# A change to a kernel

A Trainium2 kernel in raw Bass. Each change is traced through the code before it is run; then its result is given, and at the end why.

## The inputs

From the reference program:

~~~python
D_MODEL = 1024
BATCH = 1
SEQ = 512
DEPTH = 1
DEC_BATCH = 8
DEC_SEQ = 4
PAST_LEN = 4096
PAGE_SIZE = 128
MIX_WIDTH = D_MODEL
GROUP_W = MIX_WIDTH // 4
D_FF = 2816
NORM_EPS = 1e-6
A_CONV = 3
A_COLS = 3 * GROUP_W
B_CONV = 31
B_LN_EPS = 1e-5
B_COLS = 2 * GROUP_W
C_HEAD = 64
C_HEADS = GROUP_W // C_HEAD
C_DECAY_LORA = 32
C_A_LORA = 32
C_V_LORA = 16
C_G_LORA = 64
C_GN_EPS = 64e-5
C_COLS = 3 * GROUP_W + C_DECAY_LORA + C_A_LORA + C_G_LORA
POOL_WINDOWS = (2, 4, 8, 16)
POOL_GROUPS = len(POOL_WINDOWS)
POOL_GW = GROUP_W // POOL_GROUPS
POOL_BUF = max(POOL_WINDOWS) - 1
D_COLS = GROUP_W
IN_COLS = A_COLS + B_COLS + C_COLS + D_COLS
kernel_name = 'hymba_style_conv_rwkv7_pool_macaron_decoder_step'
~~~

The reference program's inputs, by name, type and shape:

~~~text
x_prompt: float32 [1, 512, 1024]
x_sample: float32 [8, 4, 1024]
state_conv_a: float32 [1, 8, 2, 256]
state_conv_b: float32 [1, 8, 30, 256]
state_shift_c: float32 [1, 8, 896]
state_wkv_c: float32 [1, 8, 4, 64, 64]
state_pool_d: float32 [1, 8, 15, 256]
ffn1_pre_g: float32 [1, 1024]
ffn1_post_g: float32 [1, 1024]
ffn1_w_gate: float32 [1, 1024, 2816]
ffn1_w_up: float32 [1, 1024, 2816]
ffn1_w_down: float32 [1, 2816, 1024]
mix_pre_g: float32 [1, 1024]
mix_post_g: float32 [1, 1024]
w_in: float32 [1, 1024, 2432]
w_out: float32 [1, 1024, 1024]
a_conv_w: float32 [1, 3, 256]
b_conv_w: float32 [1, 31, 256]
b_conv_b: float32 [1, 256]
b_ln_g: float32 [1, 256]
b_ln_b: float32 [1, 256]
c_mu: float32 [1, 896]
c_w0: float32 [1, 256]
c_w2: float32 [1, 32, 256]
c_a0: float32 [1, 256]
c_a2: float32 [1, 32, 256]
c_g2: float32 [1, 64, 256]
c_v0: float32 [0, 256]
c_v1: float32 [0, 256, 16]
c_v2: float32 [0, 16, 256]
c_k_k: float32 [1, 256]
c_k_a: float32 [1, 256]
c_r_k: float32 [1, 4, 64]
c_ln_g: float32 [1, 256]
c_ln_b: float32 [1, 256]
d_w: float32 [1, 4, 64, 64]
d_scale: float32 [1, 256]
ffn2_pre_g: float32 [1, 1024]
ffn2_post_g: float32 [1, 1024]
ffn2_w_gate: float32 [1, 1024, 2816]
ffn2_w_up: float32 [1, 1024, 2816]
ffn2_w_down: float32 [1, 2816, 1024]
~~~

## The kernel

This version passes the check below. Parts that the changes do not touch are left out, as marked.

~~~python
import numpy as np
from contextlib import ExitStack
import concourse.bass as bass
from concourse import mybir
F32 = mybir.dt.float32
F32R = mybir.dt.float32r
ALU = mybir.AluOpType
ACT = mybir.ActivationFunctionType
MUL, ADD, SUB = ALU.mult, ALU.add, ALU.subtract
P = 128
D = 1024
KD = D // P
# ... lines 13 to 20 stand in the diff
G = 256
C = 64
NC_ = NP_ // C
# ... lines 24 to 26 left out
CONVB = 31
LORA, K0, K1, R0, R1, V0, V1, DD0, DD1, BV0, BV1, BG0, BG1, AC0, AC1, AH0, AH1, AB0, AB1 = range(19)
IN_TILES = (16, 12, 13, 10, 11, 14, 15, 17, 18, 6, 7, 8, 9, 4, 5, 0, 1, 2, 3)
NIN = len(IN_TILES)
C_TILE = (6, 2, 3, 0, 1, 4, 5)
# ... lines 32 to 46 left out
LORAW = 256
# ... lines 48 to 81 left out
def program(nc, a, o):
    with ExitStack() as ctx:
        sems = {}
        def S(name):
            if name not in sems:
                sems[name] = ctx.enter_context(nc.semaphore(name))
            return sems[name]
        def sb(name, shape, dt=F32):
# ... lines 90 to 96 stand in the diff
        con = sb("con", [NCON])
        par = sb("par", [NPAR])
        lora_w = sb("lora_w", [LORAW])
        dwbd = sb("dwbd", [2, P])
        onemka = sb("onemka", [2])
        rb = sb("rb", [N])
        st = sb("st", [3, 24])
# ... lines 104 to 107 left out
        def at(space, name, shape, dt=F32, offset=None):
            size = 4 * int(np.prod(shape))
            off = spots[space] if offset is None else offset
            if offset is None:
                spots[space] += size + 31 & ~31
# ... lines 113 to 119 stand in the diff
        tb = tb3[:, 0:2]
        sq3 = at("ffn", "sq3", [2, 3, N])
        rbp = at("ffn", "rbp", [N])
        mixf = at("mix", "mixf", [KD, N])
        ar = at("mix", "ar", [2, 2, N])
        bt = at("mix", "bt", [2, N])
        kt = at("mix", "kt", [2, N])
        bhkh = at("mix", "bhkh", [4, N])
        bh, kh = bhkh[:, 1::-1], bhkh[:, 2:4]
        v = at("mix", "v", [2, N])
        gg = at("mix", "gg", [2, N])
        bo = at("mix", "bo", [2, N])
        pend = at("mix", "pend", [2, 16])
        ya, yb, yd = mixf[:, 0:2, :], mixf[:, 2:4, :], mixf[:, 6:8, :]
# ... lines 134 to 138 left out
        lo, lo2 = lor[:, 0], lor[:, 1]
# ... lines 140 to 186 left out
        qs0 = at("xl", "qs0", [2, 2, NS])
        qex1 = at("xl", "qex1", [NB * C])
        qex2 = at("xl", "qex2", [NB * C])
        assert spots["xl"] <= XH + (KD + 6) * 4 * N
# ... lines 191 to 205 stand in the diff
        FFN2 = MIX0 + NIN + KD + 1
        assert FFN_UNITS % 4 == 0 and FFN2 % 4 == 0
        SKIP = MIX0 + NIN
        def load(sp, u0, i, s, src, k):
            sp.wait_ge(S("w_lo"), i * 4 + (u0 + s + 1))
            sp.dma_start(raw[:, s % RAW, 0:k, :].rearrange("p k n -> p (k n)"), src).then_inc(S(f"w_full{s % RAW}"), 16)
        def split_hi(act, u0, i, s, k, skip=0):
            loads = (u0 + s) // RAW + 1 - (SKIP % RAW == s % RAW and u0 + s > SKIP)
            act.wait_ge(S(f"w_full{s % RAW}"), i * 32 + 16 * loads)
            act.wait_ge(S("unit_done"), i * 4 + (u0 + s + 1))
            act.activation(wh[:, s % 4, 0:k, :], raw[:, s % RAW, 0:k, :], ACT.Copy
                           ).then_inc(S("w_hi"), 1 + skip)
        def split_lo(dve, u0, i, s, k, skip=0):
            dve.wait_ge(S("w_hi"), i * 4 + (u0 + s + 1))
            dve.tensor_tensor(wl[:, s % 4, 0:k, :], raw[:, s % RAW, 0:k, :], wh[:, s % 4, 0:k, :].bitcast(F32), SUB
                              ).then_inc(S("w_lo"), 1 + skip)
        def split_ready(pe, u0, i, s):
# ... lines 223 to 243 stand in the diff
                m = pe.matmul(ps[:, 6, t:t + 1], a3[:, 0, window(t)], ones[:, 0:1], start=True, stop=True)
            m.then_inc(S("n_sum"), 1)
        def spread_root_pe(pe):
# ... lines 247 to 254 stand in the diff
            act.wait_ge(S("n_first"), 1)
# ... lines 256 to 262 stand in the diff
            dve.wait_ge(S("n_root"), 1)
# ... lines 264 to 270 stand in the diff
            return 1 + 4 * (n // 2) + (2 * h + second if n < 5 else h)
        def half_sums_pe(pe, n, h, second):
            pe.wait_ge(S("n_ssq"), mark(n, h, second) + 1)
            for i, a_ in enumerate((1, 2) if second else (0,)):
                for j in range(3):
                    m = pe.matmul(ps[:, 2 * second + h, 3 * i + j:3 * i + j + 1], a3[:, a_, window(3 * h + j)], ones[:, 0:1],
                                  start=True, stop=True)
            m.then_inc(S("n_sum"), 1)
        def half_spread_pe(pe, n, h, second):
# ... lines 280 to 286 stand in the diff
        def half_root_act(act, n, h, second):
            if second:
                act.wait_ge(S("h_square"), 10 * (n // 2) + 5 * h + 5)
                act.activation(st2[:, 2, trio(h)], st2[:, 0, trio(h)], ACT.Sqrt, scale=1.0 / D, bias=C_("eps", 1)).then_inc(S("n_root"), 1)
            elif n == 3:
                act.wait_ge(S("n_sum"), mark(n, h) + 1)
                act.activation(st[:, 1, trio(h)], ps[:, h, 0:3], ACT.Sqrt, scale=1.0 / D, bias=C_("eps", 1)).then_inc(S("n_root"), 1)
            else:
                act.wait_ge(S("h_var"), 2 * (n // 4) + h + 1)
# ... lines 296 to 302 stand in the diff
                return
            dve.wait_ge(S("n_sum"), mark(n, h) + 1)
            dve.wait_ge(S("n_late"), 1 if n == 1 else 2 + h)
            dve.scalar_tensor_tensor(st[:, 0, trio(h)], ps[:, h, 0:3], 1.0 / D, st[:, 0, 8 + 3 * h:11 + 3 * h], MUL, ADD
                                     ).then_inc(S("h_var"), 1)
        def half_rec_dve(dve, n, h, second):
            root = st2[:, 2, trio(h)] if second else st[:, 1, trio(h)]
            dve.wait_ge(S("n_root"), mark(n, h, second) + 1)
            if second and n == 3:
                dve.scalar_tensor_tensor(st[:, 0, 8 + 3 * h:11 + 3 * h], root, 1e-6, root, MUL, MUL).then_inc(S("n_late"), 1)
            dve.reciprocal((st2[:, 3] if second else st[:, 2])[:, trio(h)], root).then_inc(S("n_rec"), 1)
        def square_dve(dve, n, h):
# ... lines 315 to 319 left out
            dve.scalar_tensor_tensor(u, ps[:, 2 + h, 3:6], c, r, MUL, MUL).then_inc(S("h_square"), 1)
            dve.wait_ge(S("h_square"), b + 1)
            dve.scalar_tensor_tensor(u, ps[:, 2 + h, 0:3], 2.0, u, MUL, ADD).then_inc(S("h_square"), 1)
# ... lines 323 to 330 left out
        def squares_act(act, n, k, src, gain=None):
# ... lines 332 to 394 left out
        def update_dve(dve, n, h, k):
            c = part_of(h)
            dve.wait_ge(S("n_rb"), mark(n, h) + 1)
            dve.scalar_tensor_tensor(tb[:, k % 2, c], f[:, k, c], par_(f"g{n}", k), rbp[:, c], MUL, MUL).then_inc(S("h_t"), 1)
        def add_dve(dve, n, h, k):
            c = part_of(h)
            dve.wait_ge(S("h_t"), row(n, h, k) + 1 - KD)
            dve.tensor_tensor(x[:, k, c], x[:, k, c], tb[:, k % 2, c], ADD).then_inc(S("h_x_new"), 1)
        def high_act(act, n, h, k):
            c = part_of(h)
            act.wait_ge(S("h_x_new"), row(n, h, k) + 1 - KD)
            act.activation(xh[:, k, c], x[:, k, c], ACT.Copy, scale=par_(f"g{n + 1}", k)).then_inc(S("n_xh"), 1)
# ... lines 407 to 411 left out
        def rows_dve(dve, n, h, first, last):
            for k in range(first, last):
                update_dve(dve, n, h, k)
                if k:
                    low_dve(dve, n, h, k - 1)
# ... lines 417 to 429 stand in the diff
            if n < 5:
                half_sums_pe(pe, n, 0, 1)
            second(5, 0, 2)
            half_spread_pe(pe, n, 0, 0)
            second(5, 2, 8).then_inc(S("unit_done"), 1)
            second(6, 0, 8).then_inc(S("unit_done"), 1)
            if n < 5:
                half_spread_pe(pe, n, 0, 1)
            second(7, 0, 8).then_inc(S("unit_done"), 1)
        def ramp_pe(pe, n, u):
            def come(h, j):
                pe.wait_ge(S("n_xl"), row(n, h, j) + 1)
            pe.wait_ge(S("n_rb"), mark(n, 0, 1) + 1)
            for j in range(KD):
                come(0, j)
# ... lines 445 to 451 stand in the diff
                    half_sums_pe(pe, n, 1, 1)
# ... lines 453 to 470 stand in the diff
                half_squares_act(act, n, 0, d)
# ... lines 472 to 537 left out
        def final_dve(dve, leave_half):
            def some(first, last):
                for k in range(first, last):
                    final_update(0, k)
                    dve.wait_ge(S("h_t"), row(5, 0, k) + 1 - KD)
# ... lines 543 to 549 stand in the diff
                half_squares_dve(dve, 5, 0, d)
# ... lines 551 to 577 left out
        def final_pool(pool):
            for k in BY_POOL:
                pool.wait_ge(S("h_t"), row(5, 1, k) + 1 - KD)
                pool.tensor_tensor(x[:, k, part_of(1)], x[:, k, part_of(1)], tb3[:, k % 3, part_of(1)], ADD).then_inc(S("y_pool"), 1)
        def ffn_sp(sp, q, u0, begun=0):
# ... lines 583 to 592 left out
        def ffn_pe(pe, q, u0, n):
            u, dn = u0, 0
            def input_ready(j):
                pe.wait_ge(S("n_xl"), j + 1)
            for s in range(0 if q else 4):
                split_ready(pe, u, 0, s)
# ... lines 599 to 609 stand in the diff
            for g, (f0, nf) in enumerate(GROUPS):
                with pe.Fori(0 if g else 1, nf // 2) as i:
                    for s in range(4):
# ... lines 613 to 619 stand in the diff
                def down_free(d):
                    pe.wait_ge(S(f"d_out{q}"), dn + d + 1)
                if g == 2:
                    for s in range(4):
# ... lines 624 to 639 stand in the diff
        def silu_act(act, q, i, f0, s):
            act.wait_ge(S(f"gate{q}"), i * 2 + (f0 + s + 1))
            act.activation(silu[:, s % 2], silu[:, s % 2], ACT.Silu).then_inc(S(f"silu{q}"), 1)
        def hidden_dve(dve, q, u, i, f0, s):
            unit_done(dve, u, i, 2 * s)
            dve.wait_ge(S(f"h_mul{q}"), i * 2 + (f0 + s + 1))
            if q:
# ... lines 647 to 657 stand in the diff
            one = "p a n -> p (a n)"
            dve.tensor_copy(hh[:, j].rearrange(one), h32[:, s % 2]).then_inc(S(f"h_hi{q}"), 1)
            dve.wait_ge(S(f"h_hi{q}"), i * 2 + (f0 + s + 1))
            dve.tensor_tensor(hl[:, j].rearrange(one), h32[:, s % 2], hh[:, j].rearrange(one).bitcast(F32), SUB
                              ).then_inc(S(f"h_lo{q}"), 1)
        def down_dve(dve, q, u, g, d, n):
            if g == 2 and d >= 2:
# ... lines 665 to 674 stand in the diff
        def down_act(act, q, g, d, n):
            if g == 2:
                act.wait_ge(S(f"d_out{q}"), 4 + 2 * KD + d + 1)
# ... lines 678 to 716 left out
        def ffn_dve(dve, q, u0, n):
# ... lines 718 to 754 left out
            def leave_half(h, d):
                if h:
                    unit_done(dve, u - KD, 0, d)
                else:
# ... lines 759 to 765 stand in the diff
                hand_over_dve(dve, n, u, leave_half)
        def in_pair(m):
            return m if m < 4 else m % 2
        OUT_D, OUT_A = 5, 4
        OUT0 = NIN + 1
        def in_out(eng, m):
            eng.wait_ge(S("in_dve"), m + 1)
        def steps(t, at_, pad):
            return t[..., at_:at_ + NB * (pad + NT)].rearrange("p (b c) -> p b c", c=pad + NT)[:, :, pad:]
        def comp(t):
# ... lines 776 to 783 stand in the diff
            def __call__(self, ins):
# ... lines 785 to 827 left out
        wide = tmp2[:, 1, 0:NB // 2 * NT * CONVB].rearrange("p (b t k) -> p b t k", b=NB // 2, k=CONVB)
# ... lines 829 to 905 left out
        def side(name):
            return 1 if name in TURNS[1] else 0
        def bank(name, p):
            return ps[:, 2 * (1 - side(name)) + p]
        def left(pe, name, p):
# ... lines 911 to 937 left out
        def rows(c):
# ... lines 939 to 941 left out
        def wkv_pe(pe, t, s):
# ... lines 943 to 978 left out
            if s == 1:
                b = [job(h) for h in range(2)]
                for p in range(2):
                    for c in range(2):
                        at_ = (2 * p + 1 - c) * P
# ... lines 984 to 1072 left out
        yc = ar[:, :, 0, :]
        def chain_act(act, t, hop):
# ... lines 1075 to 1084 left out
            if hop in ("s0", "s1"):
# ... lines 1086 to 1088 left out
                for h in range(2):
                    dst = sst[hp[h], ch % 2, :, C * h:C * h + C] if ch < NC_ - 1 else sfin[hp[h]]
# ... lines 1091 to 1153 left out
        def q_pe(pe, step):
# ... lines 1155 to 1234 left out
            if step == "b_mean":
# ... lines 1236 to 1238 left out
                pe.wait_ge(S("wide"), 10)
                for n in range(2):
# ... lines 1241 to 1247 stand in the diff
                pe.wait_ge(S("b_sq"), 2)
                freed(pe, ("b", 1), 0)
# ... lines 1250 to 1261 left out
        def q_act(act, step):
            if step == "b_silu":
                for p in range(2):
                    act.wait_ge(S("b_norm"), p + 1)
                    act.activation(yb[:, p], yb[:, p], ACT.Silu, bias=par_("bn", p)).then_inc(S("b_y"), 1)
# ... lines 1267 to 1312 left out
        def q_dve(dve, step):
# ... lines 1314 to 1317 left out
            for p in range(2):
# ... lines 1319 to 1342 left out
                if step == "q9":
                    wait_q(dve, 9, p)
                    dve.wait_ge(S("q3"), p + 1)
                    dve.tensor_tensor(yc[:, p, DT], bank(("q", 9), p)[:, 0:NS], qs0[:, p, 1], ADD).then_inc(S("q9"), 1)
# ... lines 1347 to 1352 left out
            if step == "b_root":
                dve.wait_ge(S("b_spread"), 1)
                for p in range(2):
                    g = par_("bg", p)
                    dve.scalar_tensor_tensor(yb[:, p, 0:NP_], bank(("b", 2), 0), g, yb[:, p, 0:NP_], MUL, MUL)
                    dve.scalar_tensor_tensor(yb[:, p, DT], bank(("b", 2), 1)[:, 0:NS], g, yb[:, p, DT], MUL, MUL).then_inc(S("b_norm"), 1)
# ... lines 1359 to 1365 stand in the diff
        Y_ORDER = (0, 1, 6, 7, 2, 3, 4, 5)
        y32 = (ya[:, 0], ya[:, 1], yb[:, 0], yb[:, 1], mixf[:, 4], mixf[:, 5], yd[:, 0], yd[:, 1])
        def split_y_hi(act, n):
            act.activation(xh[:, Y_ORDER[n]], y32[Y_ORDER[n]], ACT.Copy).then_inc(S("y_hi"), 1)
        def split_y_lo(dve, n):
            dve.wait_ge(S("y_hi"), n + 1)
# ... lines 1372 to 1383 stand in the diff
                    for p in range(2):
                        pe.wait_ge(S("lo2"), 1)
# ... lines 1386 to 1393 stand in the diff
                    pe.wait_ge(S("kk_sq"), 2)
                    for p in range(2):
# ... lines 1396 to 1399 left out
                if m == 8:
                    pe.wait_ge(S("kk_rec"), 1)
                    pe.wait_ge(S("lora_out"), 6)
                    for p in range(2):
                        spread_pe(pe, 4 + 2 * p, 5 + 2 * p, p).then_inc(S("kk_spread"), 1)
                if m == 10:
                    for p in range(2):
# ... lines 1407 to 1420 stand in the diff
            for t, s in STAGES:
                wkv_pe(pe, t, s)
# ... lines 1423 to 1425 left out
            ad, b_, late = Y_ORDER[:4], Y_ORDER[4:6], Y_ORDER[6:]
# ... lines 1427 to 1433 stand in the diff
            part(0, ad[0:1])
            chain_pe(pe, 3, "u0")
# ... lines 1436 to 1445 left out
            split_ready(pe, MIX0, 0, OUT0 + 1)
            part(1, ad[0:1])
            pe.wait_ge(S("y_out"), 4)
# ... lines 1449 to 1455 stand in the diff
            for p in range(2):
# ... lines 1457 to 1463 left out
                spread_pe(pe, 4 + 2 * p, 5 + 2 * p, p).then_inc(S("c_spread"), 1)
# ... lines 1465 to 1477 stand in the diff
                for h in range(2):
                    c = (p * 5 + t) * 2 + h
                    last = pe.matmul(out[C * h:C * h + C], st[:, 2, c:c + 1].to_broadcast([P, C]), right, start=True, stop=True)
            return last
        def mixer_act(act):
            for m in range(3, NIN + 2):
# ... lines 1484 to 1488 left out
                if m - 2 in (BG0, BG1):
                    in_out(act, m - 2)
                    act.activation(yb[:, m - 2 - BG0], yb[:, m - 2 - BG0], ACT.Sigmoid).then_inc(S("b_gate"), 1)
# ... lines 1492 to 1498 stand in the diff
                    act.activation(lo2[64:P], lo[64:P], ACT.Sigmoid).then_inc(S("lo2"), 1)
# ... lines 1500 to 1514 stand in the diff
                if m == 8:
                    act.wait_ge(S("kk_max"), 1)
                    act.activation(st[:, 1, 0:20], st[:, 0, 0:20], ACT.Sqrt).then_inc(S("kk_root"), 1)
                if m in (9, 10):
# ... lines 1519 to 1524 left out
                    act.activation(kh[:, p], kh[:, p], ACT.Exp, scale=-CD).then_inc(S("exps"), 1)
                    act.wait_ge(S("exps"), 2 * p + 1)
                    act.activation(ll[:, p], ll[:, p], ACT.Exp, scale=-CD).then_inc(S("exps"), 1)
# ... lines 1528 to 1555 left out
        def mixer_dve(dve):
# ... lines 1557 to 1579 left out
            def shifted(n):
                j, w = C_TILE[n], n % 2
                dst = {LORA: lo, K0: kp[:, 0], K1: kp[:, 1], R0: ar[:, 0, 1], R1: ar[:, 1, 1], V0: v[:, 0], V1: v[:, 1]}[n]
# ... lines 1583 to 1593 left out
            def pool_means():
                dve.wait_ge(S("pool_d"), 4)
                for g in range(4):
                    i, rows = g // 2, slice(64 * (g % 2), 64 * (g % 2) + 64)
# ... lines 1598 to 1608 left out
            def leave(n):
                unit_done(dve, MIX0, 0, n)
                if n <= V1:
                    parts = pieces(pc[:, C_TILE[n]], n, 513, 1)
                elif n in (BV0, BV1):
                    parts = pieces(zb[:, n - BV0], n, 542, 30)
                elif n in (AC0, AC1):
                    parts = pieces(ub[:, n - AC0], n, 514, 2)
                elif n in (DD0, DD1):
                    dve.wait_ge(S("pads"), 3)
                    parts = pieces(db[:, n - DD0], n, 527, 15)
                elif n in (AH0, AH1):
                    parts = pieces(ub[:, n - AH0], n, 514, 2)
                    in_out(dve, AC0 + n - AH0)
                    for dst, src, r in parts:
                        last = dve.tensor_tensor(dst, dst, src, MUL)
# ... lines 1625 to 1635 stand in the diff
            dve.wait_ge(S("n_rb"), 5)
            for m in range(2, NIN + 2):
# ... lines 1638 to 1688 left out
                if m == 8:
                    for p in range(2):
                        dve.wait_ge(S("lora_out"), 4)
# ... lines 1692 to 1694 left out
                        dve.scalar_tensor_tensor(bo[:, p], ar[:, p, 1], par_("rk", p), kp[:, p], MUL, MUL).then_inc(S("rk"), 1)
                    dve.wait_ge(S("kk_sum"), 1)
                    dve.tensor_scalar(st[:, 0, 0:20], ps[:, 4, 0:20], 1e-24, None, ALU.max).then_inc(S("kk_max"), 1)
                    dve.wait_ge(S("kk_root"), 1)
                    dve.reciprocal(st[:, 2, 0:20], st[:, 1, 0:20]).then_inc(S("kk_rec"), 1)
                if m == 10:
                    for p in range(2):
                        dve.wait_ge(S("kk_spread"), p + 1)
                        dve.tensor_tensor(ar[:, p, 0, 0:NP_], ps[:, 4 + 2 * p], ar[:, p, 0, 0:NP_], MUL)
                        dve.tensor_tensor(ar[:, p, 0, DT], ps[:, 5 + 2 * p, 0:NS], ar[:, p, 0, DT], MUL).then_inc(S("kk"), 1)
                        dve.wait_ge(S("kk"), p + 1)
                        do(dve.scalar_tensor_tensor(bh[:, p], ar[:, p, 0], -1.0, bh[:, p], MUL, MUL))
# ... lines 1707 to 1713 stand in the diff
                        dve.tensor_tensor(ar[:, p, 1], ar[:, p, 1], ll[:, p], MUL)
                        do(dve.tensor_tensor(ar[:, p, 0], ar[:, p, 0], bt[:, p], MUL))
# ... lines 1716 to 1735 left out
                q_dve(dve, BESIDE.get((t, s), "none"))
# ... lines 1737 to 1743 stand in the diff
                split_y_lo(dve, n)
            for p in range(2):
                g = par_("cg", p)
                dve.wait_ge(S("c_spread"), p + 1)
                dve.scalar_tensor_tensor(yc[:, p, 0:NP_], ps[:, 4 + 2 * p], g, yc[:, p, 0:NP_], MUL, MUL)
                dve.scalar_tensor_tensor(yc[:, p, DT], ps[:, 5 + 2 * p, 0:NS], g, yc[:, p, DT], MUL, MUL).then_inc(S("c_norm"), 1)
                dve.wait_ge(S("c_norm"), p + 1)
                do(dve.scalar_tensor_tensor(mixf[:, 4 + p], yc[:, p], par_("cb", p), bo[:, p], ADD, ADD))
                dve.tensor_tensor(mixf[:, 4 + p], mixf[:, 4 + p], gg[:, p], MUL).then_inc(S("c_y"), 1)
            for n in (6, 7):
                split_y_lo(dve, n)
            for m in range(4):
                if m == 2:
                    split_lo(dve, MIX0, 0, OUT0 + 4 + m, KD)
# ... lines 1758 to 1764 stand in the diff
                    split_lo(dve, MIX0, 0, OUT0 + 4 + m, KD)
            squares_dve(dve, 3, 3)
            def leave_half(h, d):
                if h:
# ... lines 1769 to 1775 stand in the diff
            load(sp, 0, 0, 0, a["w_gu0"][0], KD)
# ... lines 1777 to 1784 left out
            for k in range(KD):
                sp.wait_ge(S("y_first"), k + 1)
                sp.dma_start(o["y"][:, k, part_of(0)], x[:, k, part_of(0)]).then_inc(S("out"), 16)
            for k in range(KD):
# ... lines 1789 to 1792 left out
                sp.dma_start(o["y"][:, k, part_of(1)], x[:, k, part_of(1)]).then_inc(S("out"), 16)
# ... lines 1794 to 1796 left out
            pe.sem_inc(S("unit_done"), SPL)
# ... lines 1798 to 1847 left out
def pack(inp):
    i = {k: np.asarray(v) for k, v in inp.items()}
    one = {k: v[0] for k, v in i.items() if v.shape[0] == 1}
# ... lines 1851 to 1856 left out
        for g, (f0, nf) in enumerate(GROUPS):
# ... lines 1858 to 1860 left out
    rows = {"g0": "ffn1_pre_g", "g1": "ffn1_post_g", "g2": "mix_pre_g", "g3": "mix_post_g", "g4": "ffn2_pre_g",
# ... lines 1862 to 1883 left out
def unpack(r):
    y = r["y"].transpose(1, 0, 2).reshape(D, N).T
    out = [y[:NP_].reshape(1, NP_, D), y[NP_:].reshape(NB, NT, D)]
    def rows(v, n):
# ... lines 1888 to 1906 left out
~~~

## The check

Each version is built for the chip and then run in the instruction-level simulator with its race detector on. The run must end, and the outputs must be finite and agree with the reference within bounds. A version can fail by a data race, a semaphore race, a deadlock, NaN or inf, wrong values, a read of memory that it has not written, or a refusal by the build. The simulator fills memory that was never written with NaN and refuses most reads of bytes that still belong to an earlier tile. The race detector takes semaphore waits and drains, with what follows from them, as order. Queue order serves between TensorE's matmuls and transposes, except in the row-tile case below; on another engine it does not order a compute instruction's write after an earlier compute instruction's read, whatever the distance. It also counts as data races, when nothing orders them, two engines on one PSUM bank and 32-partition quadrant, reads included; two matmuls from different row tiles of one tiling mode into one bank and quadrant; and two Pool instructions in which different Q7 cores both read or both write the same 16 partitions, the cores being counted from each operand's start partition. A wait on an engine's compute instruction covers its earlier compute instructions. Most reads of SBUF or PSUM bytes last written under another tensor's name are refused, padding included.

## Change 1, to the kernel above

~~~diff
--- before.py
+++ after.py
@@ -13,8 +13,8 @@
 NP_, NB, NT = 512, 8, 4
 NS = NB * NT
 N = NP_ + NS
-H = N // 2
-HP = NP_ - H
+H = 256
+WIDE = (H, N - H)
 F = 2816
 FT = F // P
 GROUPS = ((0, 6), (6, 8), (14, 8))
@@ -90,7 +90,8 @@
             return ctx.enter_context(nc.sbuf_tensor(name, [P] + shape, dt))
         x = sb("x", [KD, N])
         XH = nc.sbuf_base + 31 & ~31
-        xh, xl = sb("xh", [KD, N], F32R), sb("xl", [KD, N], F32R)
+        xhl = sb("xhl", [2, KD, N], F32R)
+        xh, xl = xhl[:, 0], xhl[:, 1]
         RAW, SPL = 2, 4
         raw = sb("raw", [RAW, KD, P])
         wh, wl = sb("wh", [SPL, KD, P], F32R), sb("wl", [SPL, KD, P], F32R)
@@ -113,7 +114,8 @@
             assert off + size <= END, (name, off + size, END)
             return nc.alloc_sbuf_tensor_at(name, [P] + shape, dt, offset=off)
         f = at("ffn", "f", [KD, N])
-        hh, hl = at("ffn", "hh", [8, N], F32R), at("ffn", "hl", [8, N], F32R)
+        hhl = at("ffn", "hhl", [2, 8, N], F32R)
+        hh, hl = hhl[:, 0], hhl[:, 1]
         silu = at("ffn", "silu", [2, N])
         h32 = at("ffn", "h32", [2, N])
         tb3 = at("ffn", "tb3", [3, N])
@@ -191,15 +193,15 @@
         ex = (qex0, qex1, qex2, tmp2[:, 0, 0:NB * C])
         ps = ctx.enter_context(nc.psum_tensor("ps", [P, 8, 512], F32))
         def pair(n):
-            return ps[:, 2 * n:2 * n + 2, 0:H]
+            return ps[:, 2 * n:2 * n + 2].rearrange("p a b -> p (a b)")[:, 512 - H:512 - H + N]
+        def part_out(n, h):
+            return ps[:, 2 * n + 1, 0:N - H] if h else ps[:, 2 * n, 512 - H:512]
         def C_(name, n=P, k=0, rows=P):
             return con[0:rows, CCOL[name] + k:CCOL[name] + k + n]
         def par_(name, k):
             return par[:, PCOL[name] + k:PCOL[name] + k + 1]
         ident, ones, hb = C_("ident"), C_("ones"), C_("hb")
         hsel = hb.rearrange("p (h c) -> p h c", h=2)[:, :, 0]
-        def halves(t):
-            return t.rearrange("p (a b) -> p a b", a=2)
         block = ctx.enter_context(nc.Block())
         FFN_UNITS = sum(2 * nf + KD for _, nf in GROUPS)
         MIX0 = FFN_UNITS
@@ -223,21 +225,23 @@
             pe.wait_ge(S("w_lo"), i * 4 + (u0 + s + 1 + RAW))
         def unit_done(eng, u0, i, s):
             eng.wait_ge(S("unit_done"), i * 4 + (u0 + s + 1 + SPL))
-        def product(pe, out, s, order, right_h, right_l, before=None, opens=True, closes=True, parts=(0, 1)):
+        def product(pe, n, s, order, right, before=None, opens=True, closes=True, parts=(0, 1)):
             for j in order:
                 if before:
                     before(j)
-                for left, right in ((wh, right_h), (wh, right_l), (wl, right_h)):
-                    first, final = left is wh and right is right_h, left is wl
-                    for n in parts:
-                        last = pe.matmul(out[:, n], left[:, s, j], right[:, j, n * H:n * H + H], start=first and opens and j == order[0],
-                                         stop=final and closes and j == order[-1])
+                first, final = opens and j == order[0], closes and j == order[-1]
+                big, small = right[:, 0, j], right[:, 1, j]
+                for left, moving in ((wh, big), (wh, small), (wl, big)):
+                    start, stop = first and left is wh and moving is big, final and left is wl
+                    for h in parts:
+                        last = pe.matmul(part_out(n, h), left[:, s, j], moving[:, part_of(h)], start=start, stop=stop)
             return last
         def tok(t):
             return slice(128 * t, 128 * t + 128) if t < 4 else slice(N - 128, N)
         def window(t):
             n, j = divmod(t, 3)
-            return slice(n * H + (0, P, H - P)[j], n * H + (0, P, H - P)[j] + P)
+            first = n * H + (0, P, WIDE[n] - P)[j]
+            return slice(first, first + P)
         def sums_pe(pe):
             pe.wait_ge(S("n_ssq"), 1)
             for t in range(6):
@@ -247,8 +251,10 @@
             pe.wait_ge(S("n_rec"), 1)
             for t in range(6):
                 k, j = divmod(t, 3)
-                wide = P if j < 2 else H - 2 * P
-                last = pe.matmul(ps[:, 6 + k, P * j:P * j + wide], st[:, 2, t:t + 1].to_broadcast([P, P]),
+                wide = P if j < 2 else WIDE[k] - 2 * P
+                if not wide:
+                    continue
+                last = pe.matmul(part_out(3, k)[:, P * j:P * j + wide], st[:, 2, t:t + 1].to_broadcast([P, P]),
                                  ident[:, P - wide:P], start=True, stop=True)
             last.then_inc(S("n_spread"), 1)
         def root_act(act):
@@ -256,7 +262,7 @@
             act.activation(st[:, 1, 0:6], st2[:, 0, 0:6], ACT.Sqrt, scale=1.0 / D, bias=C_("eps", 1)).then_inc(S("n_root"), 1)
         def rb_act(act):
             act.wait_ge(S("n_spread"), 1)
-            act.activation(halves(rb[:]), pair(3), ACT.Copy).then_inc(S("n_rb"), 1)
+            act.activation(rb[:], pair(3), ACT.Copy).then_inc(S("n_rb"), 1)
         def stats_dve(dve):
             dve.wait_ge(S("n_sum"), 1)
             dve.tensor_copy(st2[:, 0, 0:6], ps[:, 6, 0:6]).then_inc(S("n_first"), 1)
@@ -264,7 +270,7 @@
             dve.scalar_tensor_tensor(st[:, 0, 8:14], st[:, 1, 0:6], 1e-6, st[:, 1, 0:6], MUL, MUL).then_inc(S("n_late"), 1)
             dve.reciprocal(st[:, 2, 0:6], st[:, 1, 0:6]).then_inc(S("n_rec"), 1)
         def part_of(h):
-            return slice(H * h, H * h + H)
+            return slice(H, N) if h else slice(0, H)
         def trio(h):
             return slice(3 * h, 3 * h + 3)
         def mark(n, h, second=0):
@@ -280,7 +286,9 @@
             pe.wait_ge(S("n_rec"), mark(n, h, second) + 1)
             src = st2[:, 3] if second else st[:, 2]
             for j in range(3):
-                wide = P if j < 2 else H - 2 * P
+                wide = P if j < 2 else WIDE[h] - 2 * P
+                if not wide:
+                    continue
                 last = pe.matmul(ps[:, 4 + 2 * second + h, P * j:P * j + wide],
                                  src[:, 3 * h + j:3 * h + j + 1].to_broadcast([P, P]), ident[:, P - wide:P], start=True, stop=True)
             last.then_inc(S("n_spread"), 1)
@@ -296,7 +304,7 @@
                 act.activation(st[:, 1, trio(h)], st[:, 0, trio(h)], ACT.Sqrt, scale=4.0 if n == 5 else 1.0).then_inc(S("n_root"), 1)
         def half_rb_act(act, n, h, second):
             act.wait_ge(S("n_spread"), mark(n, h, second) + 1)
-            act.activation((rb if second else rbp)[:, part_of(h)], ps[:, 4 + 2 * second + h, 0:H], ACT.Copy,
+            act.activation((rb if second else rbp)[:, part_of(h)], ps[:, 4 + 2 * second + h, 0:WIDE[h]], ACT.Copy,
                            scale=0.5 if n == 1 and not second else 1.0).then_inc(S("n_rb"), 1)
         def var_dve(dve, n, h):
             if n == 3:
@@ -417,13 +425,13 @@
                 add_dve(dve, n, h, k)
             if last == KD:
                 low_dve(dve, n, h, KD - 1)
-        def last_units_pe(pe, n, u0, first, order, right_h, right_l, free):
+        def last_units_pe(pe, n, u0, first, order, right, free):
             for d in range(4, KD):
                 split_ready(pe, u0, 0, first + d)
                 free(d)
-                product(pe, pair(d - 4), d - 4, order, right_h, right_l, parts=(0,)).then_inc(S("half_done"), 1)
+                product(pe, d - 4, d - 4, order, right, parts=(0,)).then_inc(S("half_done"), 1)
             def second(d, lo, hi):
-                return product(pe, pair(d - 4), d - 4, order[lo:hi], right_h, right_l, opens=lo == 0, closes=hi == KD, parts=(1,))
+                return product(pe, d - 4, d - 4, order[lo:hi], right, opens=lo == 0, closes=hi == KD, parts=(1,))
             second(4, 0, 5)
             half_sums_pe(pe, n, 0, 0)
             second(4, 5, 8).then_inc(S("unit_done"), 1)
@@ -445,7 +453,7 @@
                 for s in range(3):
                     if j == 0:
                         split_ready(pe, u, 0, s)
-                    product(pe, pair(s), s, (j,), xh, xl, opens=j == 0, closes=j == KD - 1, parts=(0,))
+                    product(pe, s, s, (j,), xhl, opens=j == 0, closes=j == KD - 1, parts=(0,))
                 if j == 2:
                     half_sums_pe(pe, n, 1, 0)
                 if j == 3:
@@ -453,18 +461,18 @@
                     half_spread_pe(pe, n, 1, 0)
                 if j == 4:
                     split_ready(pe, u, 0, 3)
-                    product(pe, pair(3), 3, range(5), xh, xl, closes=False, parts=(0,))
+                    product(pe, 3, 3, range(5), xhl, closes=False, parts=(0,))
                 if j > 4:
-                    product(pe, pair(3), 3, (j,), xh, xl, opens=False, closes=j == KD - 1, parts=(0,))
+                    product(pe, 3, 3, (j,), xhl, opens=False, closes=j == KD - 1, parts=(0,))
                 if j == 5:
                     half_spread_pe(pe, n, 1, 1)
             pe.wait_ge(S("n_rb"), mark(n, 1, 1) + 1)
             for j in range(KD - 2):
                 come(1, j)
                 for s in range(4):
-                    product(pe, pair(s), s, (j,), xh, xl, opens=j == 0, closes=False, parts=(1,))
+                    product(pe, s, s, (j,), xhl, opens=j == 0, closes=False, parts=(1,))
             for s in range(4):
-                product(pe, pair(s), s, (KD - 2, KD - 1), xh, xl, None if s else lambda j: come(1, j), opens=False, parts=(1,)
+                product(pe, s, s, (KD - 2, KD - 1), xhl, None if s else lambda j: come(1, j), opens=False, parts=(1,)
                         ).then_inc(S("unit_done"), 1)
         def hand_over_act(act, n, u):
             for d in range(4, KD):
@@ -543,7 +551,7 @@
                     dve.tensor_tensor(x[:, k, part_of(0)], x[:, k, part_of(0)], tb3[:, k % 3, part_of(0)], ADD).then_inc(S("y_first"), 1)
             def final_update(h, k):
                 dve.wait_ge(S("n_spread"), mark(5, h) + 1)
-                dve.scalar_tensor_tensor(tb3[:, k % 3, part_of(h)], f[:, k, part_of(h)], par_("g5", k), ps[:, 4 + h, 0:H], MUL, MUL
+                dve.scalar_tensor_tensor(tb3[:, k % 3, part_of(h)], f[:, k, part_of(h)], par_("g5", k), ps[:, 4 + h, 0:WIDE[h]], MUL, MUL
                                          ).then_inc(S("h_t"), 1)
             for d in range(4, KD):
                 leave_half(0, d)
@@ -599,11 +607,11 @@
                 if s == 3:
                     pe.wait_ge(S("n_rb"), 1)
                 if s == 2:
-                    product(pe, pair(s), s, range(KD // 2), xh, xl, closes=False)
+                    product(pe, s, s, range(KD // 2), xhl, closes=False)
                     spread_root_pe(pe)
-                    product(pe, pair(s), s, range(KD // 2, KD), xh, xl, opens=False).then_inc(S("unit_done"), 1)
+                    product(pe, s, s, range(KD // 2, KD), xhl, opens=False).then_inc(S("unit_done"), 1)
                     continue
-                product(pe, pair(s), s, range(KD), xh, xl, input_ready if s == 0 else None).then_inc(S("unit_done"), 1)
+                product(pe, s, s, range(KD), xhl, input_ready if s == 0 else None).then_inc(S("unit_done"), 1)
                 if s == 1:
                     pe.wait_ge(S("in_con"), 48)
                     sums_pe(pe)
@@ -613,7 +621,7 @@
                         split_ready(pe, u, i, s)
                         pe.wait_ge(S(f"h_mul{q}"), i * 2 + (f0 + s // 2 + 1))
                         pe.wait_ge(S(f"d_out{q}"), dn + s + 1)
-                        product(pe, pair(s), s, range(KD), xh, xl).then_inc(S("unit_done"), 1)
+                        product(pe, s, s, range(KD), xhl).then_inc(S("unit_done"), 1)
                 u += 2 * nf
                 def hidden_ready(j):
                     pe.wait_ge(S(f"h_lo{q}"), f0 + j + 1 + 2)
@@ -624,16 +632,16 @@
                         split_ready(pe, u, 0, s)
                         pe.wait_ge(S(f"h_mul{q}"), f0 + nf + 2 - (s < 2))
                         down_free(s)
-                        product(pe, pair(s), s, range(nf), hh, hl, hidden_ready if s == 0 else None
+                        product(pe, s, s, range(nf), hhl, hidden_ready if s == 0 else None
                                 ).then_inc(S("unit_done"), 1)
-                    last_units_pe(pe, 4 * q + 1, u, 0, range(nf), hh, hl, down_free)
+                    last_units_pe(pe, 4 * q + 1, u, 0, range(nf), hhl, down_free)
                     continue
                 with pe.Fori(0, 2) as i:
                     for s in range(4):
                         split_ready(pe, u, i, s)
                         pe.wait_ge(S(f"h_mul{q}"), f0 + nf + 2 - (s < 2))
                         pe.wait_ge(S(f"d_out{q}"), i * 4 + (dn + s + 1))
-                        product(pe, pair(s), s, range(nf), hh, hl, hidden_ready if s == 0 else None
+                        product(pe, s, s, range(nf), hhl, hidden_ready if s == 0 else None
                                 ).then_inc(S("unit_done"), 1)
                 u += KD
                 dn += KD
@@ -647,11 +655,11 @@
                 dve.wait_ge(S("n_rb"), mark(3, 1, 1) + 1)
             else:
                 dve.wait_ge(S("n_rb"), 1)
-            dve.tensor_tensor(halves(silu[:, s % 2]), pair(2 * (s % 2)), halves(rb[:]), MUL).then_inc(S(f"gate{q}"), 1)
+            dve.tensor_tensor(silu[:, s % 2], pair(2 * (s % 2)), rb[:], MUL).then_inc(S(f"gate{q}"), 1)
             unit_done(dve, u, i, 2 * s + 1)
             dve.wait_ge(S(f"silu{q}"), i * 2 + (f0 + s + 1))
             dve.wait_ge(S(f"h_lo{q}"), i * 2 + (f0 + s + 1))
-            dve.tensor_tensor(halves(h32[:, s % 2]), halves(silu[:, s % 2]), pair(2 * (s % 2) + 1), MUL
+            dve.tensor_tensor(h32[:, s % 2], silu[:, s % 2], pair(2 * (s % 2) + 1), MUL
                               ).then_inc(S(f"h_mul{q}"), 1)
             dve.wait_ge(S(f"h_mul{q}"), i * 2 + (f0 + s + 1 + 2))
             j = bass.ds(i * 2 + s, 1) if not isinstance(i, int) else slice(2 * i + s, 2 * i + s + 1)
@@ -665,10 +673,10 @@
                 squares_dve(dve, n, d - 1)
             unit_done(dve, u, 0, d)
             if g == 0:
-                dve.tensor_copy(halves(f[:, d]), pair(d % 4)).then_inc(S(f"d_out{q}"), 1)
+                dve.tensor_copy(f[:, d], pair(d % 4)).then_inc(S(f"d_out{q}"), 1)
             else:
                 dve.wait_ge(S(f"d_out{q}"), 4 + KD * (g - 1) + d + 1)
-                dve.tensor_tensor(halves(f[:, d]), pair(d % 4), halves(f[:, d]), ADD).then_inc(S(f"d_out{q}"), 1)
+                dve.tensor_tensor(f[:, d], pair(d % 4), f[:, d], ADD).then_inc(S(f"d_out{q}"), 1)
             if g == 2 and n < 5:
                 dve.wait_ge(S(f"d_out{q}"), 4 + 2 * KD + d + 1)
                 cross_dve(dve, n, d)
@@ -759,7 +767,7 @@
                     dve.wait_ge(S("half_done"), 4 * (n // 2) + d - 3)
                 dve.wait_ge(S(f"d_out{q}"), 4 + KD + d + 1)
                 c = part_of(h)
-                dve.tensor_tensor(f[:, d, c], ps[:, 2 * (d - 4) + h, 0:H], f[:, d, c], ADD).then_inc(S("f_half"), 1)
+                dve.tensor_tensor(f[:, d, c], part_out(d - 4, h), f[:, d, c], ADD).then_inc(S("f_half"), 1)
             if n == 5:
                 final_dve(dve, leave_half)
             else:
@@ -776,8 +784,7 @@
             return t.rearrange("p (b c) -> p b c", c=NT)
         def pieces(dst, m, at_, pad):
             src = pair(in_pair(m))
-            return ((dst[:, pad:pad + H], src[:, 0], rb[:, 0:H]), (dst[:, pad + H:pad + NP_], src[:, 1, 0:HP], rb[:, H:NP_]),
-                    (steps(dst, at_, pad), comp(src[:, 1, HP:H]), comp(rb[:, NP_:N])))
+            return ((dst[:, pad:pad + NP_], src[:, 0:NP_], rb[:, 0:NP_]), (steps(dst, at_, pad), comp(src[:, NP_:N]), comp(rb[:, NP_:N])))
         class Chain:
             def __init__(self, eng, name):
                 self.eng, self.name, self.n = eng, name, 0
@@ -1241,7 +1248,7 @@
                     freed(pe, ("b", 0), n)
                 for p in range(2):
                     for n in range(2):
-                        last = pe.matmul(bank(("b", 0), n)[:, 0:H], ones, yb[:, p, n * H:n * H + H], start=p == 0, stop=p == 1)
+                        last = pe.matmul(part_out(1 - side(("b", 0)), n), ones, yb[:, p, part_of(n)], start=p == 0, stop=p == 1)
                 last.then_inc(S("b_mean"), 1)
             if step == "b_var":
                 pe.wait_ge(S("q10"), 2)
@@ -1359,7 +1366,7 @@
             if step == "b_mean":
                 dve.wait_ge(S("b_mean"), 1)
                 for p in range(2):
-                    dve.scalar_tensor_tensor(halves(yb[:, p]), pair(1 - side(("b", 0))), -1.0 / G, halves(yb[:, p]), MUL, ADD).then_inc(S("b_cen"), 1)
+                    dve.scalar_tensor_tensor(yb[:, p], pair(1 - side(("b", 0))), -1.0 / G, yb[:, p], MUL, ADD).then_inc(S("b_cen"), 1)
             if step == "b_var":
                 dve.wait_ge(S("b_dev"), 1)
                 dve.reciprocal(st[:, 2, 0:5], st[:, 1, 0:5]).then_inc(S("b_rec"), 1)
@@ -1372,12 +1379,11 @@
             k = Y_ORDER[n]
             dve.tensor_tensor(xl[:, k], y32[k], xh[:, k].bitcast(F32), SUB).then_inc(S("y_lo"), 1)
         def mixer_pe(pe):
-            A, B = pair(2), pair(3)
             ramp_pe(pe, 1, MIX0)
             for m in range(4, NIN):
                 split_ready(pe, MIX0, 0, m)
                 in_out(pe, {4: 0, 5: 1}.get(m, m - 2))
-                product(pe, pair(in_pair(m)), m % 4, range(KD), xh, xl).then_inc(S("unit_done"), 2 if m == NIN - 1 else 1)
+                product(pe, in_pair(m), m % 4, range(KD), xhl).then_inc(S("unit_done"), 2 if m == NIN - 1 else 1)
                 if m in (4, 5, 6):
                     rows = (slice(0, 32), slice(32, 64), slice(64, P))[m - 4]
                     in_out(pe, 3)
@@ -1386,8 +1392,8 @@
                         if m > 4:
                             pe.wait_ge(S("lora_out"), 2 * (m - 4) - 1 + p)
                         for n in range(2):
-                            last = pe.matmul((A, B)[p][:, n], lora_w[rows, P * p:P * p + P],
-                                             (lo if m == 5 else lo2)[rows, n * H:n * H + H], start=True, stop=True)
+                            last = pe.matmul(part_out(2 + p, n), lora_w[rows, P * p:P * p + P],
+                                             (lo if m == 5 else lo2)[rows, part_of(n)], start=True, stop=True)
                         last.then_inc(S("lora"), 1)
                 if m == 7:
                     pe.wait_ge(S("lora_out"), 5)
@@ -1407,14 +1413,14 @@
                         pe.wait_ge(S("kk"), p + 1)
                         pe.wait_ge(S("rk"), p + 1)
                         for n in range(2):
-                            last = pe.matmul((A, B)[p][:, n], hb, bo[:, p, n * H:n * H + H], start=True, stop=True)
+                            last = pe.matmul(part_out(2 + p, n), hb, bo[:, p, part_of(n)], start=True, stop=True)
                         last.then_inc(S("bo_sum"), 1)
                 if m == 17:
                     pe.wait_ge(S("bonus"), 2)
                     for p in range(2):
                         pe.wait_ge(S("diff"), p + 1)
                         for n in range(2):
-                            last = pe.matmul((A, B)[p][:, n], dwbd[:, p], yd[:, p, n * H:n * H + H], start=True, stop=True)
+                            last = pe.matmul(part_out(2 + p, n), dwbd[:, p], yd[:, p, part_of(n)], start=True, stop=True)
                         last.then_inc(S("d_map"), 1)
             in_out(pe, NIN - 2)
             pe.wait_ge(S("fac"), 2)
@@ -1427,7 +1433,7 @@
             def y_ready(j):
                 pe.wait_ge(S("y_lo"), Y_ORDER.index(j) + 1)
             def part(m, order):
-                product(pe, pair(m), (OUT0 + m) % 4, order, xh, xl, y_ready, opens=order[0] == Y_ORDER[0], closes=False)
+                product(pe, m, (OUT0 + m) % 4, order, xhl, y_ready, opens=order[0] == Y_ORDER[0], closes=False)
             chain_pe(pe, 3, "in0")
             freed_all(pe, 0)
             split_ready(pe, MIX0, 0, OUT0)
@@ -1449,7 +1455,7 @@
             pe.wait_ge(S("q9"), 2)
             for p in range(2):
                 for n in range(2):
-                    last = pe.matmul(pair(2 + p)[:, n], hb, yc[:, p, n * H:n * H + H], start=True, stop=True)
+                    last = pe.matmul(part_out(2 + p, n), hb, yc[:, p, part_of(n)], start=True, stop=True)
                 last.then_inc(S("c_mean"), 1)
             part(1, ad[1:4])
             pe.wait_ge(S("c_sq"), 2)
@@ -1465,13 +1471,13 @@
             part(0, b_[1:2])
             part(1, b_)
             for m in range(2):
-                product(pe, pair(m), (OUT0 + m) % 4, late, xh, xl, y_ready, opens=False).then_inc(S("unit_done"), 1)
+                product(pe, m, (OUT0 + m) % 4, late, xhl, y_ready, opens=False).then_inc(S("unit_done"), 1)
             for m in range(2, 4):
                 split_ready(pe, MIX0, 0, OUT0 + m)
-                product(pe, pair(m), (OUT0 + m) % 4, Y_ORDER, xh, xl).then_inc(S("unit_done"), 1)
+                product(pe, m, (OUT0 + m) % 4, Y_ORDER, xhl).then_inc(S("unit_done"), 1)
             def out_free(m):
                 pe.wait_ge(S("o_out"), m - 3)
-            last_units_pe(pe, 3, MIX0, OUT0, Y_ORDER, xh, xl, out_free)
+            last_units_pe(pe, 3, MIX0, OUT0, Y_ORDER, xhl, out_free)
         def spread_pe(pe, big, small, p):
             for t in range(5):
                 out, right = (ps[:, big, tok(t)], ident) if t < 4 else (ps[:, small, 0:NS], ident[:, P - NS:P])
@@ -1492,7 +1498,7 @@
                 if m == 19:
                     for p in range(2):
                         act.wait_ge(S("d_map"), p + 1)
-                        act.activation(halves(yd[:, p]), pair(2 + p), ACT.Copy, scale=par_("ds", p)).then_inc(S("d_out_y"), 1)
+                        act.activation(yd[:, p], pair(2 + p), ACT.Copy, scale=par_("ds", p)).then_inc(S("d_out_y"), 1)
                 if m == 3:
                     act.wait_ge(S("xm"), 1)
                     act.activation(lo2[0:32], lo[0:32], ACT.Tanh)
@@ -1500,15 +1506,15 @@
                 if m == 5:
                     for p in range(2):
                         act.wait_ge(S("lora"), p + 1)
-                        act.activation(halves(bt[:, p]), pair(2 + p), ACT.Sigmoid, bias=par_("w0", p)).then_inc(S("lora_out"), 1)
+                        act.activation(bt[:, p], pair(2 + p), ACT.Sigmoid, bias=par_("w0", p)).then_inc(S("lora_out"), 1)
                 if m == 6:
                     for p in range(2):
                         act.wait_ge(S("lora"), 2 + p + 1)
-                        act.activation(halves(bh[:, p]), pair(2 + p), ACT.Sigmoid, bias=par_("a0", p)).then_inc(S("lora_out"), 1)
+                        act.activation(bh[:, p], pair(2 + p), ACT.Sigmoid, bias=par_("a0", p)).then_inc(S("lora_out"), 1)
                 if m == 7:
                     for p in range(2):
                         act.wait_ge(S("lora"), 4 + p + 1)
-                        act.activation(halves(gg[:, p]), pair(2 + p), ACT.Copy).then_inc(S("lora_out"), 1)
+                        act.activation(gg[:, p], pair(2 + p), ACT.Copy).then_inc(S("lora_out"), 1)
                     for p in range(2):
                         act.wait_ge(S("kkraw"), p + 1)
                         act.activation(kt[:, p], ar[:, p, 0], ACT.Square).then_inc(S("kk_sq"), 1)
@@ -1625,11 +1631,11 @@
                     do(last)
                     parts = tuple((dst, dst, r) for dst, _, r in parts)
                 elif n in (AB0, AB1):
-                    ya_ = halves(ya[:, n - AB0])
+                    ya_ = ya[:, n - AB0]
                     do(dve.tensor_tensor(ya_, pair(in_pair(n)), ya_, MUL))
-                    parts = ((ya_, ya_, halves(rb[:])),)
+                    parts = ((ya_, ya_, rb[:]),)
                 else:
-                    parts = ((halves(yb[:, n - BG0]), pair(in_pair(n)), halves(rb[:])),)
+                    parts = ((yb[:, n - BG0], pair(in_pair(n)), rb[:]),)
                 for dst, src, r in parts:
                     last = dve.tensor_tensor(dst, src, r, MUL)
                 last.then_inc(S("in_dve"), 1)
@@ -1707,7 +1713,7 @@
                 if m == 12:
                     for p in range(2):
                         dve.wait_ge(S("bo_sum"), p + 1)
-                        dve.tensor_tensor(halves(bo[:, p]), pair(2 + p), halves(v[:, p]), MUL).then_inc(S("bonus"), 1)
+                        dve.tensor_tensor(bo[:, p], pair(2 + p), v[:, p], MUL).then_inc(S("bonus"), 1)
                 if m == 12:
                     for p in range(2):
                         dve.wait_ge(S("exps"), 2 * p + 2)
@@ -1737,7 +1743,7 @@
             q_dve(dve, "b_root")
             for p in range(2):
                 dve.wait_ge(S("c_mean"), p + 1)
-                dve.scalar_tensor_tensor(halves(yc[:, p]), pair(2 + p), -1.0 / C, halves(yc[:, p]), MUL, ADD).then_inc(S("c_cen"), 1)
+                dve.scalar_tensor_tensor(yc[:, p], pair(2 + p), -1.0 / C, yc[:, p], MUL, ADD).then_inc(S("c_cen"), 1)
             dve.wait_ge(S("c_root"), 1)
             dve.reciprocal(st[:, 2, 0:20], st[:, 1, 0:20]).then_inc(S("c_rec"), 1)
             for n in (4, 5):
@@ -1758,7 +1764,7 @@
                 if m >= 2:
                     squares_dve(dve, 3, m - 1)
                 unit_done(dve, MIX0, 0, OUT0 + m)
-                dve.tensor_copy(halves(f[:, m]), pair(m)).then_inc(S("o_out"), 1)
+                dve.tensor_copy(f[:, m], pair(m)).then_inc(S("o_out"), 1)
                 dve.wait_ge(S("o_out"), m + 1)
                 cross_dve(dve, 3, m)
                 if m != 2:
@@ -1769,7 +1775,7 @@
                     unit_done(dve, MIX0, 0, OUT0 + d)
                 else:
                     dve.wait_ge(S("half_done"), 4 + d - 3)
-                dve.tensor_copy(f[:, d, part_of(h)], ps[:, 2 * (d - 4) + h, 0:H]).then_inc(S("f_half"), 1)
+                dve.tensor_copy(f[:, d, part_of(h)], part_out(d - 4, h)).then_inc(S("f_half"), 1)
             hand_over_dve(dve, 3, FFN2, leave_half)
         @block.sync
         def _(sp):
~~~

### Trace

1. The diff, hunk by hunk.
- Constants: `H = 256` (was N // 2 = 272), `WIDE = (256, 288)`, `HP` removed.
- `xhl` [2, KD, N] replaces tensors `xh` and `xl`; `hhl` [2, 8, N] replaces `hh` and `hl`.
- `pair(n)` becomes a flat 544-column view of banks 2n and 2n+1; `part_out` is new; `halves` is gone.
- `product` takes a pair number and the combined right operand; `window` is recomputed.
- `spread_root_pe`, `half_spread_pe`: widths from `WIDE`, zero width skipped. `rb_act`, `half_rb_act`: matching reads.
- `part_of`: 0:256 and 256:544.
- `last_units_pe`, `ramp_pe`, `ffn_pe`, the mixer and out-projection calls: new arguments, same semaphores.
- `final_update`, `leave_half`, `down_dve`, `hidden_dve`: PSUM reads through the new views.
- `pieces`: two pieces instead of three.
- `b_mean`, lora, `bo_sum`, `d_map`, `c_mean`: matmuls to `part_out`, reads through `pair`.

2. Geometry of `pair`. The flattened view has 1024 columns, and `[:, 512 - H:512 - H + N]` is 256:800. Columns 256..511 are bank 2n, and 512..799 are bank 2n+1 columns 0..287. `part_out(n, 0)` is bank 2n, 256:512; `part_out(n, 1)` is bank 2n+1, 0:288. Token 255 is the last column of the even bank, and token 256 is column 0 of the odd one. The two writes tile the read exactly. Each matmul stays in one bank, as the Trainium skill's PSUM page requires. VectorE and ScalarE reads across both banks are legal: its page on advanced details says that one instruction may read multiple banks. Outside `pieces`, the old reads of `pair` spanned both banks too, so the same bank pair is claimed.

3. `product`. For j = order[0], `big` and `small` are bound once, so `moving is big` tests the very object in the tuple. The flags run (wh, big): start; (wh, small): neither; (wl, big): stop if j is the last. With parts (0, 1) each start goes to a different bank, so neither clears the other's bits. The inner variable is `h`, so `n` is not overwritten between trips. Were it still `n`, the bank would drift; `for h in parts` closes that. Shapes: `right[:, 0, j]` is [P, 544], and `moving[:, part_of(h)]` is 256 or 288 wide, equal to `part_out`.

4. Combined tensors. `xh` took 8·544·4 = 17408 bytes, a multiple of 32, so plane 1 of `xhl` starts where `xl` would start on an aligned base. `hh` has the same size, so the `ffn` spots do not move. Do any reads meet another name? Writers such as `act.activation(xh[:, k, c], ...)` and `tensor_tensor(xl[:, k], ...)` now write `xhl`, and `product` reads `xhl`. The scratch laid over it (`qs0`, `qex1`) is dead by the out-projection: each row is rewritten by `split_y_hi` and `split_y_lo` before `y_ready`, which waits for `y_lo`. In the loop, `hh[:, j]` with `bass.ds(i * 2 + s, 1)` now indexes an access pattern with a fixed offset. It keeps an [P, 1, N] shape for `rearrange(one)`, and the plane offset is simply added. No printed line conflicts with that, although the builder's code is not visible.

5. Windows and statistics. t = 0..5 gives starts 0, 128, 128, 256, 384, 416. The last ends at 544. All lie within their own half: 0..255 and 256..543. Is the duplicate t = 2 harmful? It fills statistics column 2 with tokens 128..255, finite and never spread. All three columns of `trio(0)` remain written, so `Sqrt` and `reciprocal` read no unwritten byte.

6. Spread. k = 0: j = 0, 1 write 128 columns each, and j = 2 has `wide` = 0 and is skipped; `last` is the j = 1 matmul, so `n_spread` is still incremented once. k = 1: j = 2 has `wide` = 32, destination columns 256..287, `ident[:, 96:128]`. This selects window rows 96..127, which are tokens 512..543. In `half_spread_pe` the destination starts at column 0 of bank 4 + 2·second + h, and the reads are `0:WIDE[h]`, 256 or 288. In the full form, `part_out(3, k)` and `pair(3)` agree. `final_update` also reads 0:WIDE[h] from the half form, so it matches.

7. Do the sums collide with products, now that the even parts sit high in the bank? `sums_pe` writes bank 6, columns 0..5. `stats_dve` reads these before `n_rec`; `spread_root_pe` waits for that, and its start in bank 6 destroys nothing needed. Product s = 3 waits `n_rb` >= 1. In `last_units_pe`, half sums for h = 0 go to banks 0 and 2 after part 0 there has closed; `n_ssq` stands behind the half's squares, which come from `f`. The open part 1 groups are in odd banks. In `ramp_pe`, part 0 groups are open in even banks 0, 2, 4, 6, while `half_sums_pe(pe, n, 1, ...)` uses banks 1 and 3 and the spreads use 5 and 7. With parity unchanged, no start clears an open group.

8. Bank conflicts. `leave_half` for d = 4..7, h = 0 reads banks 0, 2, 4, 6 after `half_done`, while PE works in 1, 3, 5, 7. The bank of `part_out(d - 4, h)` is 2(d-4)+h, identical to the former operand's bank. Every replaced matmul likewise keeps its bank, so each former wait guards the same resource.

9. `half_root_act`, `half_rec_dve`, `square_dve`: operands are columns 0:3 and 3:6 of banks h or 2+h, written by `3 * i + j`. They do not depend on `H`. The squares helpers are partly left out; the printed users take `part_of`, whose boundary of 256 agrees with `window`.

10. `pieces`. For K0, pad 1: `dst[:, 1:513]` takes tokens 0..511, and `steps(dst, 513, 1)` takes 32 tokens as 8 by 4, with `comp(src[:, 512:544])`. The old first two pieces covered 272 + 240 = 512 tokens; the coverage is equal. Does dropping an instruction starve a wait? `in_dve` is incremented on `last` only, once per m, and `do(last)` is called once for AH. No count changes. For AB, `do` orders the in-place `ya_` product before the second one.

11. Mixer matmuls. Lora at m = 4, 5, 6 uses rows 0..31, 32..63, 64..127: different row groups into banks 4..7. The next set waits `lora_out >= 2 * (m - 4) - 1 + p`, with m = 5, p = 0 giving 1, the evacuation of pair 2. That evacuation follows `lora`, which follows completion, so row tiles do not overlap. `part_out(2 + p, n)` and `pair(2 + p)` agree for lora, bonus, `d_map` and `c_mean`.

12. `b_mean`. The old output was `bank(("b", 0), n)`, bank 2(1 - side) + n; the new one is `part_out(1 - side, n)`, the same bank. `freed` is asked for both n. Column use shifts to 256..511 in the even bank; the interior of `freed` is left out, but its arguments name whole banks. The reader `pair(1 - side(...))` takes the same 544 columns.

13. Leftovers. No printed line still names `HP`, `halves`, `A` or `B` as PSUM pairs, or an equal-halves `n * H + H`. The output DMAs of `y` use `part_of(0)` and `part_of(1)`, which tile 0..543.

14. Weighing. Nothing found leads to a fault. The riskiest new access is the flat two-bank read `pair(n)` against the unequal writes, closed by `return ps[:, 2 * n + 1, 0:N - H] if h else ps[:, 2 * n, 512 - H:512]`. What remains is a dynamic slice on the planes of `hhl` and dependence of an unseen line on the old `H`. The forecast is that the version passes.

Verdict before the run: it passes the check (chance of passing: 88 in 100).

### Result

The version passed the check. It also gave the right result on a Trainium2 chip.

## Why change 1 passed

A near version was refused by the build:

~~~text
AssertionError: Matmult output 0 (ps): the access pattern [[4096, 128], [0, 2], [1, 256]] ([step, count] pairs, steps in elements) names some elements more than once. No semaphore wait can go between two writes of one instruction, and bass does not define which of them stays (an accumulating DMA loses additions). Name each element once, or split the instruction into several, each waiting for the one before to complete.
  line 1805, in program: @block.tensor
  line 1808, in _: ffn_pe(pe, 0, 0, 0)
  line 618, in ffn_pe: product(pe, s, s, range(KD), xhl, input_ready if s == 0 else None).then_inc(S("unit_done"), 1)
[cut]
~~~

From that version to this one:

~~~diff
--- before.py
+++ after.py
@@ -231,13 +231,9 @@
                     before(j)
                 first, final = opens and j == order[0], closes and j == order[-1]
-                if 0 in parts:
-                    out = part_out(n, 0)
-                    pe.matmul(out, wl[:, s, j], right[:, 0, j, 0:H], start=first, stop=False)
-                    last = pe.matmul(out.unsqueeze(1).to_broadcast([P, 2, H]), wh[:, s, j], right[:, :, j, 0:H], start=False, stop=final)
-                if 1 in parts:
-                    out = part_out(n, 1)
-                    pe.matmul(out, wh[:, s, j], right[:, 0, j, H:N], start=first, stop=False)
-                    pe.matmul(out, wh[:, s, j], right[:, 1, j, H:N], start=False, stop=False)
-                    last = pe.matmul(out, wl[:, s, j], right[:, 0, j, H:N], start=False, stop=final)
+                big, small = right[:, 0, j], right[:, 1, j]
+                for left, moving in ((wh, big), (wh, small), (wl, big)):
+                    start, stop = first and left is wh and moving is big, final and left is wl
+                    for h in parts:
+                        last = pe.matmul(part_out(n, h), left[:, s, j], moving[:, part_of(h)], start=start, stop=stop)
             return last
         def tok(t):
~~~

The place most easily broken is `product`, now fed by the combined `xhl` and `hhl` over unequal token parts of 256 and 288. Each trip issues separate matmuls, `for left, moving in ((wh, big), (wh, small), (wl, big))`, into `part_out(n, h)`. Each output names every element once: 256 columns of the even bank or 288 of the odd. The three products add up through separate instructions, with `start` only on the first.

The near version instead gave one matmul the output `out.unsqueeze(1).to_broadcast([P, 2, H])`, so that `wh` met both planes of `right` at once. The message prints that output as `[[4096, 128], [0, 2], [1, 256]]`: step 0, count 2, over 256 columns. The build refuses it because an instruction's output must name each element once. That rule comes from the message. The Trainium skill's DMA page states a like rule for DMA destinations but says nothing for a matmul.

The geometry also holds. `pair(n)` covers flat columns 256 to 799, which are exactly the two `part_out` ranges, and each matmul stays in one bank as the PSUM page requires. Windows, spreads and reads follow 256 and 288. The right result on the chip is a run; what the near version would compute on a chip is not run.

The trace in hindsight. The forecast was right. Steps 2 and 3 decided it, though step 3 never asked whether an output repeats an element; the operands it lists answer that.
Step 6 is false for the full form: "`last` is the j = 1 matmul". In `spread_root_pe` the increment follows all six trips, so it sits on the t = 5 matmul; only `half_spread_pe` with h = 0 ends at j = 1.
Step 9 is false in naming PSUM banks as the operands of all three helpers: `half_rec_dve` reads only `st` and `st2`, and `half_root_act` reads PSUM only for n = 3 with `second` unset. Those `trio(h)` columns do not depend on `H` either, so its conclusion stands.
Step 8 is false: "while PE works in 1, 3, 5, 7". PE also writes even banks then: part 0 of later units.
Step 4 (scratch "dead by the out-projection", dynamic slice), step 9 (squares helpers) and step 12 (`freed`) rested on left-out lines or unseen builder code; the pass settles these for the check.

To carry over. When a change to a matmul combines two operand planes or splits the output unequally, check that each instruction's output names every element once and stays in one bank, and that the flat PSUM read covers exactly the columns the parts write.
